# A change to a kernel

A Trainium2 kernel in raw Bass. Each change is traced through the code before it is run; then its result is given, and at the end why.

## The inputs

From the reference program:

~~~python
D_MODEL = 1024
BATCH = 1
SEQ = 512
DEPTH = 1
ROPE_THETA = 10000.0
NORM_EPS = 1e-6
Q_BLOCK = 128
DIFF_HEADS = 4
DIFF_HEAD_DIM = 64
DIFF_V_DIM = 2 * DIFF_HEAD_DIM
DIFF_WIDTH = DIFF_HEADS * DIFF_V_DIM
DIFF_QK_COLS = DIFF_HEADS * 2 * DIFF_HEAD_DIM
MLA_HEADS = 4
MLA_NOPE = 128
MLA_ROPE = 64
MLA_V = 128
MLA_Q_RANK = 384
MLA_KV_RANK = 256
MLA_WIDTH = MLA_HEADS * MLA_V
SPLIT_SIZES = (DIFF_QK_COLS, DIFF_QK_COLS, DIFF_WIDTH, DIFF_WIDTH,
               MLA_Q_RANK, MLA_KV_RANK, MLA_ROPE, MLA_WIDTH,
               D_MODEL, D_MODEL)
IN_COLS = sum(SPLIT_SIZES)
GRID_W = 64
CTX_LEN = 256
N_MIXERS = 2
N_HY_LAYERS = (DEPTH + N_MIXERS - 1) // N_MIXERS
N_ML_LAYERS = DEPTH // N_MIXERS
EPS = 1e-6
SHORT_W = 3
HY_EMB_BANDS = 16
HY_EMB_DIM = 1 + 2 * HY_EMB_BANDS
HY_FILTER_WIDTH = 64
HY_MAX_DECAY = math.log(1e-2) / 0.3
HY_MIN_DECAY = math.log(1e-2) / 1.5
ML_INNER = 2 * D_MODEL
ML_HEADS = 4
ML_HEAD_DIM = ML_INNER // ML_HEADS
ML_QKV_BLOCK = 4
def setup_inputs(seed=0):
    out = dict(first_inputs(seed))
    for name, value in second_inputs(seed + 1).items():
        if name != "x":
            out[name + "_2"] = value
    return out
def setup_inputs(seed=0):
    import zlib
    import numpy as np
    out = dict(_drawn_inputs(seed))
    spreads = {}
    factors = {'diff_lambda_q1': 8.0,
     'diff_lambda_k1': 5.835,
     'diff_lambda_q2': 200.0,
     'diff_lambda_k2': 2.683,
     'diff_subln': 4.235,
     'mla_q_norm': 8.0,
     'mla_kv_norm': 8.0,
     'mod_b_2': 3.383,
     'norm_g_2': 8.0,
     'final_g_2': 19.799,
     'hy_b_in_2': 8.0,
     'hy_sc_b_2': 8.0,
     'hy_f_b1_2': 8.0,
     'hy_f_b2_2': 7.698,
     'hy_f_b3_2': 7.082,
     'hy_freq_2': 8.0,
     'hy_b_out_2': 200.0,
     'ffn_conv_b_2': 59.027}
    for name, (base, spread) in spreads.items():
        noise = np.random.default_rng([zlib.crc32(name.encode()), seed]).standard_normal(out[name].shape)
        drawn = base * np.exp(spread * noise) if base else spread * noise
        out[name] = jnp.asarray(drawn.astype(out[name].dtype))
    for name, factor in factors.items():
        out[name] = (out[name] * factor).astype(out[name].dtype)
    return out
~~~

## The kernel

This version passes the check below. Parts that the changes do not touch are left out, as marked.

~~~python
from contextlib import ExitStack
import math
import numpy as np
import concourse.bass as bass
from concourse import mybir
F32 = mybir.dt.float32
BF16 = mybir.dt.bfloat16
F32R = mybir.dt.float32r
I32 = mybir.dt.int32
ALU = mybir.AluOpType
ACT = mybir.ActivationFunctionType
AX = mybir.AxisListType
P = 128
SEQ, D = 512, 1024
TT = SEQ // P
KD = D // P
NORM_EPS = 1e-6
HEADS = 4
HALF = 32
UNITS = 2 * HEADS
Q_RANK, KV_RANK = 384, 256
KQ, KKV = Q_RANK // P, KV_RANK // P
DIFF_SCALE = 64 ** -0.5
MLA_SCALE = 192 ** -0.5
# ... lines 25 to 27 left out
ROWS, COLS = SEQ // 64, 64
# ... lines 29 to 33 left out
NF = SEQ // RES
CH = 256
K_SPEC = (0, 1, 3, 5)
Z_SPEC = (2, 4, 6, 7)
P_BLOCK = (4, 3, 6, 1)
# ... lines 39 to 50 stand in the diff
PI_2 = float(np.float32(np.round((TWO_PI - PI_1) * 2 ** 20) / 2 ** 20))
PI_3 = float(np.float32(TWO_PI - PI_1 - PI_2))
ROUNDER = 1.5 * 2.0 ** 23
# ... lines 54 to 56 left out
for _name, _n in (("norm_in", KD), ("norm_g1", KD), ("norm_g2", KD), ("q_norm", KQ), ("kv_norm", KKV),
                  ("hy_b_in", 24), ("hy_sc_w", 72), ("hy_sc_b", 24), ("conv_w", 9 * KF), ("conv_b", KF),
                  ("cond", KD), ("mod_b", 4 * KD), ("minus_t", TT), ("ident", P)):
    SMALL[_name] = slice(_at, _at + _n)
# ... lines 61 to 64 left out
for _name, _n in (("pos_emb", SEQ), ("f_w1", FW), ("f_w2", FW), ("f_w3", FW), ("f_b", 3), ("freq", 1)):
    EARLY[_name] = slice(_at, _at + _n)
# ... lines 67 to 70 left out
for _name, _n in (("inv_freq", HALF), ("lam", 4 * 64), ("subln", P)):
    ROWED[_name] = slice(_at, _at + _n)
# ... lines 73 to 83 left out
LAT_W = (Q_RANK + KV_RANK + 2 * HALF) // 2
PIECE = SLOT // 4
NET_AFTER = (2, 4, 6)
PIECES = 4
def slot_of(c):
    return RING - 1 if c == C_FOUT else (c if c < C_FOUT else c - 1) % (RING - 1)
def build_program(nc, x_d, pos_d, stream_d, mod_d, mod_b_d, small_d, early_d, rowed_d, masks_d,
# ... lines 91 to 93 left out
    def sem(name):
        if name not in sems:
            sems[name] = ctx.enter_context(nc.semaphore(name))
        return sems[name]
    with ctx:
# ... lines 99 to 116 left out
        hT = sb_twice("hT", [P, KD, SEQ])
        ring = sb_twice("ring", [P, RING, SLOT])
        mod_g = sb("mod_g", [P, 2, D])
# ... lines 120 to 124 left out
        sums = sb("sums", [P, 64])
# ... lines 126 to 128 left out
        bank = [ctx.enter_context(nc.psum_tensor(f"bank{i}", [P, 512], F32))[:, :] for i in range(8)]
        def at(kb, n, tiles=None):
            ap = arena[:, int(kb * 256):int(kb * 256) + n]
            return ap if tiles is None else ap.rearrange("p (a b) -> p a b", a=tiles)
        ident = small[:, SMALL["ident"]]
        def sm(name, i, parts=P):
# ... lines 135 to 140 stand in the diff
        kn = at(32, 2048, HEADS)
        mv = at(40, 2048, TT)
        qrT = at(48, 1024, 2)
# ... lines 144 to 146 left out
        lat = at(54, TT * 704, TT)
        cqT = at(65, KQ * SEQ, KQ)
        ckvT = at(71, KKV * SEQ, KKV)
        roped = [at(75, 2048, TT), at(83, 2048, TT)]
        kr2 = at(83, TT * P, TT)
# ... lines 152 to 158 stand in the diff
        rowed = at(107, N_ROWED)
        cos_t, sin_t, nsin_t = (at(109 + 0.5 * i, 128) for i in range(3))
# ... lines 161 to 165 left out
        sgd = at(91, KD * SEQ, KD)
        sgm = at(32, KD * SEQ, KD)
# ... lines 168 to 174 left out
        norm_half = [at(85, 512)[0:1, :], row[0:1, SEQ:D]]
# ... lines 176 to 181 left out
        h3T = row[0:FW, 0:SEQ]
        rope_tmp = row[:, SEQ:D]
# ... lines 184 to 191 left out
        x0c = at(0, KD * SEQ, KD)
# ... lines 193 to 200 left out
        def hyz_bank(i):
            return 4 + i if i < PIECES else 4 + (i - PIECES) % 3
# ... lines 203 to 206 left out
        hid = at(0, KF * SEQ, KF)
        conv = [at(50 + 2 * i, 512) for i in range(2)]
        x_low = x_sb[:].rearrange("p a (b c) -> p (a b) c", c=SEQ)
        hT_low = at(54, KD * SEQ, KD)
        out_tok = [at(54 + 4 * i, D) for i in range(TT)]
        x4_squares = at(44, D)
        hid_highs = at(70, 20 * SEQ, 20)
# ... lines 214 to 230 left out
        FIRST_GATE = len(pieces)
# ... lines 232 to 334 left out
        def _(pe):
# ... lines 336 to 399 left out
            def first_chunk():
# ... lines 401 to 412 left out
                for q in range(PIECES):
# ... lines 414 to 416 left out
                    for m in range(TT):
                        tokens = slice(m * P, (m + 1) * P)
                        product3(bank[4 + m], [(hT[:, 2 * q + i, tokens], x_low[:, 2 * q + i, tokens]) for i in range(2)],
                                 [(high[:, i * 512:(i + 1) * 512], low[:, i * 512:(i + 1) * 512]) for i in range(2)],
                                 start=False, stop=q == PIECES - 1, terms=((0, 1), (1, 0))).then_inc(sem("in_done"), 1)
            def project_tokens(p, n_pieces, width, b0, name, held_by, inputs, high_part, low_part, by_tile=0,
                               between=None):
                def piece_product(q, m):
                    low, high = piece_parts(p + q)
                    tokens = slice(m * P, (m + 1) * P)
# ... lines 427 to 449 left out
            def input_chunk(n, width):
                def held_by(m):
                    i = 4 * n + m
                    return ("rope_out", i + 1) if i < 8 else ("in_out", i - 7)
# ... lines 454 to 457 left out
            def turn_roped(t):
                pe.wait_ge(sem("rope_out"), 4 * t + 4)
                for h in range(HEADS):
                    i = 4 * t + h
                    take(i % 4, "qk_out", i + 1)
# ... lines 463 to 470 left out
            turn(0, [kr2[:, m, :] for m in range(TT)]).then_inc(sem("lat_turned"), 1)
            pe.wait_ge(sem("lat_scaled"), 2)
            for i in range(KQ + KKV):
                take((i + 1) % 4, "lat_out", i + 2)
                turn((i + 1) % 4, [lat[:, m, i * P:(i + 1) * P] for m in range(TT)]).then_inc(sem("lat_turned"), 1)
            pe.wait_ge(sem("lat_out"), 1 + KQ)
            chunk_landed(pe, C_UQ)
            for m in range(TT):
                take(4 + m, "qr_out", m + 1)
                product(bank[4 + m][:, 0:256], [(cqT[:, k, m * P:(m + 1) * P], cols(C_UQ, k, 512, 256, 768))
                                                for k in range(KQ)]).then_inc(sem("latq_done"), 1)
            for h in range(HEADS):
                take(4 + h, "qn_out", h + 1)
# ... lines 484 to 486 left out
            for h in range(HEADS):
                take(4 + h, "latk_out", h + 1)
                product(bank[4 + h], [(cols(C_UKV, k, h * P, P, 1024), ckvT[:, k, :]) for k in range(KKV)]).then_inc(sem("latk_done"), 1)
            for m in range(TT):
                take(4 + m, "latk_out", HEADS + m + 1)
                product(bank[4 + m], [(ckvT[:, k, m * P:(m + 1) * P], cols(C_UKV, k, 512, 512, 1024))
                                      for k in range(KKV)]).then_inc(sem("latk_done"), 1)
            pe.wait_ge(sem("qr_out"), TT)
            for b in range(2):
                take(b, "qrT_out", b + 1)
                turn(b, [qr[:, m, b * P:(b + 1) * P] for m in range(TT)]).then_inc(sem("qr_turned"), 1)
            pe.wait_ge(sem("masks_in"), 16)
            def scores(u):
# ... lines 500 to 505 stand in the diff
                    pe.wait_ge(sem("qrT_out"), 2)
                done = exps_before(u + 1)
                for b in range(5):
                    take(b, "exp_out", done)
                for a in range(1 if latent else 2):
                    for i in (0, 2, 3, 1):
                        if a == 1 and i == 1:
                            pe.wait_ge(sem("scores_done"), 2 * u + 1)
# ... lines 514 to 516 left out
                        q = slice(i * P, (i + 1) * P)
                        if latent:
                            half = slice(64 * (h % 2), 64 * (h % 2) + 64)
# ... lines 520 to 527 stand in the diff
            def fill(u):
                b = 5
                take(b, "fill_out", u + 1)
                if u < 4:
                    pe.wait_ge(sem("piece_low"), FIRST_MGATE + 4)
                    tokens = slice(u * P, (u + 1) * P)
                    lefts = [(hT[:, k, tokens], x_low[:, k, tokens]) for k in range(KD)]
                    rights = []
                    for k in range(KD):
                        low, high = piece_parts(FIRST_MGATE + k // 2)
                        c = slice(512 * (k % 2), 512 * (k % 2) + 512)
                        rights.append((high[:, c], low[:, c]))
                    ins = product3(bank[b], lefts, rights)
                else:
                    pe.wait_ge(sem("piece_low"), FIRST_GATE + u - 4 + 1)
                    low, high = piece_parts(FIRST_GATE + u - 4)
# ... lines 544 to 546 left out
            def values(u):
                latent, h = u >= HEADS, u % HEADS
                p1 = probs1[u % 2]
                def turn_probs(i):
                    b = 5 + i % 2
                    pe.wait_ge(sem("probs_ready"), 4 * u + i + 1)
                    take(b, "pT_out", 4 * u + i + 1)
                    turn(b, [p1[:, OFF[i] + j * P:OFF[i] + (j + 1) * P] for j in range(i + 1)]).then_inc(sem("p_turned"), 1)
                def weigh(i):
                    pe.wait_ge(sem("pT_out"), 4 * u + i + 1)
                    v = mv if latent else dv
                    if i == 0:
                        take(7, "o_read", u + 1)
                    product(bank[7][:, i * P:(i + 1) * P],
                            [(pT[i % 2][:, j * P:(j + 1) * P], v[:, j, h * P:(h + 1) * P])
                             for j in range(i + 1)]).then_inc(sem("pv_done"), 1)
                turn_probs(0)
                turn_probs(1)
                weigh(0)
                turn_probs(2)
                weigh(1)
                turn_probs(3)
                weigh(2)
                weigh(3)
# ... lines 571 to 573 left out
                turn(6, [o_tok[u % 2][:, m, :] for m in range(TT)]).then_inc(sem("o_turned"), 1)
            scores(0)
            fill(0)
# ... lines 577 to 584 stand in the diff
                take(b, "net_read", i + 1)
                w = early[0:(EMB, FW, FW)[i], EARLY[f"f_w{i + 1}"]]
                if i:
# ... lines 588 to 592 left out
            for i in range(12):
                split_tile(FIRST_GATE + 4 + i, x_low, i % 4, "gate_done", "gate_out", i + 1)
                if i == 1:
                    turn_output(UNITS - 1)
                if i in NET_AFTER:
                    net_layer(NET_AFTER.index(i), 4)
            for i in range(2 * KD):
                o = ((qT, kT), (qn, dv))[i // KD]
                d = i % KD
                if d == 0:
                    pe.wait_ge(sem("oT_low"), (HEADS, UNITS)[i // KD])
# ... lines 604 to 606 left out
                c = slice(i % 2 * P, (i % 2 + 1) * P)
                take(d, "merge_out", i + 1)
                product3(bank[d], [(high[:, k, c], low[:, k, c]) for k in range(HEADS)],
                         [(o[0][:, k, :], o[1][:, k, :]) for k in range(HEADS)]).then_inc(sem("merge_done"), 1)
            pe.wait_ge(sem("mod_back_in"), 16)
            pe.wait_ge(sem("mod_dve_done"), MOD_DVE)
            pe.wait_ge(sem("ones_ready"), 1)
            def modulation(j):
# ... lines 615 to 620 left out
                nc.tensor.matmul(bank[2], ones_sq, mod_g[:, j // 2, (j % 2) * 512:(j % 2) * 512 + 512],
# ... lines 622 to 653 left out
            def transform(b, tables, cos_in, sin_in):
                for half, x in ((0, cos_in), (1, sin_in)):
                    ins = product(bank[b][:, half * CH:(half + 1) * CH], [(t[half], x(res)) for res, t in tables])
                ins.then_inc(sem("spec_done"), 1)
            def table(res):
                return res, (fwd_tab[:, res, :], fwd_tab[:, RES + res, :])
# ... lines 660 to 681 left out
            def turn_normed(tag, src, k, banks):
# ... lines 683 to 688 left out
                turn(b, [src[:, m, k * P:(k + 1) * P] for m in range(TT)]).then_inc(sem(f"{tag}_turned"), 1)
# ... lines 690 to 780 left out
            for i in range(PIECES, PIECES + 8):
                split_tile(FIRST_UP + i, hT_low, i % 8, "up_done", *up_reader(i))
            first = PIECES + 8
# ... lines 784 to 799 left out
        def _(act):
            def wait(name, count):
                act.wait_ge(sem(name), count)
            def copy(out, in_):
                return nc.scalar.activation(out, in_, ACT.Copy)
            def split_high(p, past=0):
                if p < PIECES:
# ... lines 807 to 811 left out
                elif p >= PIECES and not FIRST_HYZ < p < FIRST_HYZ + PIECES:
                    name, count = piece_done(p - PIECES)
                    wait(name, 2 * past + count)
                low, high = piece_parts(p)
                copy(part(high), low).then_inc(sem("piece_high"), 1)
# ... lines 817 to 829 left out
            for k in range(KD):
                wait("n1_turned", k + 1)
                nc.scalar.activation(part(hT[:, k, :]), bank[k % 4], ACT.Identity, scale=sm("norm_in", k)).then_inc(sem("n1_high"), 1)
                if k in (1, 3):
                    split_high(2 + k // 2)
            nc.scalar.activation(st(CSILU, KD), small[:, SMALL["cond"]], ACT.Silu).then_inc(sem("cond_ready"), 1)
            for i, t in enumerate((sin_t, cos_t)):
# ... lines 837 to 841 left out
            def input_out(i):
                wait("in_done", in_done_at(i))
                m = i % 4
                if i < 12:
                    copy(dv[:, m, :], in_bank(i)).then_inc(sem("in_out"), 1)
                else:
                    c = LAT_W * (i // 4 - 3)
# ... lines 849 to 855 stand in the diff
                input_out(i)
            for i in range(4):
                qk_out(i)
# ... lines 859 to 867 left out
            nc.scalar.activation(sums[:, 60:62], sums[:, 62:64], ACT.Exp).then_inc(sem("lambda_exps"), 1)
            wait("in_out", 12)
            for m in range(TT):
                square(lat[:, m, 0:Q_RANK], SS_L + m, "lat", 2 * m, cqT[:, 0, :])
                square(lat[:, m, Q_RANK:Q_RANK + KV_RANK], SS_L + 4 + m, "lat", 2 * m + 1, cqT[:, 0, :])
            for i in range(4, 8):
                qk_out(i)
# ... lines 875 to 877 left out
            for i in range(1 + KQ + KKV):
                wait("lat_turned", i + 1)
                b = bank[i % 4]
                if i == 0:
                    ins = copy(krT, b)
                elif i <= KQ:
                    ins = nc.scalar.activation(cqT[:, i - 1, :], b, ACT.Identity, scale=sm("q_norm", i - 1))
                else:
                    ins = nc.scalar.activation(ckvT[:, i - 1 - KQ, :], b, ACT.Identity, scale=sm("kv_norm", i - 1 - KQ))
# ... lines 887 to 899 stand in the diff
                latent = u >= HEADS
                base = 32 * (u % 2)
                for a in range(1 if latent else 2):
                    wait("neg_max", scores_at(u) - (not latent and a == 0))
# ... lines 904 to 907 left out
                    for i in range(TT):
                        b, c = score_place(a, i)
# ... lines 910 to 921 stand in the diff
                    n = 4 * u + i
                    wait("p_turned", n + 1)
                    if n >= 2:
                        wait("pv_done", n - 1)
                    copy(pT[i % 2][:, 0:(i + 1) * P], bank[5 + i % 2][:, 0:(i + 1) * P]).then_inc(sem("pT_out"), 1)
            def output_out(u):
                wait("o_turned", u + 1)
                high, whole = (qn, dv) if u >= HEADS else (qT, kT)
                copy(whole[:, u % HEADS, :], bank[6])
                copy(part(high[:, u % HEADS, :]), bank[6]).then_inc(sem("oT_out"), 1)
# ... lines 932 to 943 stand in the diff
                if u >= 2:
                    split_high(FIRST_GATE + u - 2)
            act.dma_start(early, early_d).then_inc(sem("early_in"), 16)
            split_high(FIRST_GATE + 6)
            split_high(FIRST_GATE + 7)
            wait("mod_pool_done", MOD_POOL)
            for i in range(12):
                if i - 2 in NET_AFTER:
                    net_out(NET_AFTER.index(i - 2))
                split_high(FIRST_GATE + 8 + i)
# ... lines 954 to 956 left out
                if i == 1:
                    output_out(UNITS - 1)
# ... lines 959 to 961 left out
            wait("o_ready", UNITS)
# ... lines 963 to 967 left out
                act.dma_start(x_sb[:, m, :], x_d[m * P:(m + 1) * P, :]).then_inc(sem(f"x_in{m}"), 16)
            for p in range(FIRST_PD + 4, FIRST_PD + 8):
# ... lines 970 to 975 stand in the diff
                n, t = i // 4, i % 4
                nc.scalar.activation(decay[i % 2], deltas[:, n * 512:n * 512 + 512], ACT.Exp,
                                     scale=sm("minus_t", t)).then_inc(sem("decay_ready"), 1)
            def abs_out(i):
# ... lines 980 to 986 left out
                elif i:
# ... lines 988 to 990 left out
            def modg_copy(j):
                wait("modg_done", j + 1)
                copy(mod_g[:, j // 2, (j % 2) * 512:(j % 2) * 512 + 512], bank[2]).then_inc(sem("modg_out"), 1)
# ... lines 994 to 1021 left out
            def spec_copy(n):
# ... lines 1023 to 1025 left out
                copy(spec_y, bank[1]).then_inc(sem("spec_copied"), 1)
                wait("spec_done", 4 * n + 3)
                out, b = (spec_cg, 2) if n in K_SPEC else (spec_v, 3)
                copy(out, bank[b]).then_inc(sem("spec_copied"), 1)
            def high_out(tag, s, banks):
                for k in range(KD):
                    wait(f"{tag}_turned", k + 1)
                    nc.scalar.activation(part(hT[:, k, :]), bank[banks[k % len(banks)]], ACT.Identity,
                                         scale=modc[:, (2 * s + 1) * KD + k:(2 * s + 1) * KD + k + 1],
# ... lines 1035 to 1042 left out
            def hy_out(dst, b, tile, name):
                nc.scalar.activation(dst, bank[b], ACT.Identity, scale=sm("hy_sc_w", 24 + tile),
                                     bias=hy_mid[:, tile:tile + 1]).then_inc(sem(name), 1)
                nc.scalar.activation(bank[b], bank[b], ACT.Identity, bias=sm("hy_b_in", tile)).then_inc(sem(name), 1)
            def hyz_out(i):
                split_high(FIRST_HYZ + PIECES + i)
# ... lines 1049 to 1056 left out
            def z_out(c):
                wait("z_turned", c + 1)
                copy(zT[:, :, c * P:(c + 1) * P], bank[7].rearrange("p (a b) -> p a b", a=RES)).then_inc(sem("zT_out"), 1)
            def y_high_out(k):
# ... lines 1061 to 1065 left out
                copy(part(y_high(k)), x0c[:, k, :]).then_inc(sem("y_high"), 1)
# ... lines 1067 to 1106 left out
            for p in range(FIRST_HYO + PIECES, FIRST_UP + 2):
# ... lines 1108 to 1115 left out
            def hid_high_out(j):
# ... lines 1117 to 1119 left out
                copy(part(hid_high(j)), hid[:, j, :]).then_inc(sem("hid_high"), 1)
            def up_step(j, past=0):
                split_high(FIRST_UP + 2 * j + 4, past)
                if j >= 2:
                    wait("hid_out", past + (j - 1))
                    copy(part(hid_highs)[:, past + (j - 2), :], hid[:, past + (j - 2), :]).then_inc(sem("hid_high"), 1)
# ... lines 1126 to 1148 left out
        def _(pool):
            steps = [0]
            def wait(name, count):
                pool.wait_ge(sem(name), count)
            def link(ins):
                steps[0] += 1
                ins.then_inc(sem("pool_step"), 1)
                pool.wait_ge(sem("pool_step"), steps[0])
            def rsqrt(dst, src, n, width, name):
                link(nc.gpsimd.tensor_scalar(st(dst, n), st(src, n), 1.0 / width, NORM_EPS, ALU.mult, ALU.add))
# ... lines 1159 to 1176 stand in the diff
                wait("squares_done", squares_at("lat", 7))
                rsqrt(RS_L, SS_L, 4, Q_RANK, "roots")
                rsqrt(RS_L + 4, SS_L + 4, 4, KV_RANK, "roots")
# ... lines 1180 to 1188 stand in the diff
            for j in range(MOD_POOL):
                w = modw_pool[j % 2]
# ... lines 1191 to 1203 left out
                if j == ROOTS_AFTER[0]:
                    latent_roots()
# ... lines 1206 to 1213 stand in the diff
            chunk_landed(pool, C_FOUT)
            fout = chunk(C_FOUT)[0:FW, :]
# ... lines 1216 to 1220 left out
            def split_low(p, past=0):
                wait("piece_high", past + (p + 1))
                subtract(*piece_parts(p)).then_inc(sem("piece_low"), 1)
# ... lines 1224 to 1238 left out
            for m in range(TT):
# ... lines 1240 to 1243 left out
                if m == 0:
                    split_low(FIRST_HYZ)
                if m < TT - 1:
                    split_low(FIRST_HYZ + m + 1)
            for i in range(16):
                if i and i % 2 == 0:
                    z_product(i // 2 - 1)
                split_low(FIRST_HYZ + PIECES + i)
            z_product(7)
            for i in range(4):
                split_low(FIRST_HYX + PIECES + i)
            for k in range(4):
                split_low(FIRST_HYO + k)
# ... lines 1257 to 1259 left out
            for p in range(FIRST_HYO + PIECES, FIRST_UP + 2):
                split_low(p)
# ... lines 1262 to 1264 left out
            split_low(FIRST_UP + 2)
            split_low(FIRST_UP + 3)
            def up_step(j, past=0):
                split_low(FIRST_UP + 2 * j + 4, 2 * past)
# ... lines 1269 to 1273 left out
                split_low(FIRST_UP + 2 * j + 5, 2 * past)
# ... lines 1275 to 1283 left out
            for p in range(FIRST_DOWN + 4, len(pieces)):
                split_low(p)
# ... lines 1286 to 1289 left out
        def _(dve):
            steps = [0]
            V = nc.vector
            def wait(name, count):
                dve.wait_ge(sem(name), count)
            def link(ins):
                steps[0] += 1
                ins.then_inc(sem("dve_step"), 1)
                dve.wait_ge(sem("dve_step"), steps[0])
            def split_low(p):
                wait("piece_high", p + 1)
                low, high = piece_parts(p)
                V.tensor_tensor(part(low), low, part(high), ALU.subtract).then_inc(sem("piece_low"), 1)
            def wrap(r, a, k, quarter):
# ... lines 1304 to 1307 left out
                link(V.scalar_tensor_tensor(out=r, in0=k, scalar=-PI_2, in1=r, op0=ALU.mult, op1=ALU.add))
                link(V.scalar_tensor_tensor(out=r, in0=k, scalar=-PI_3, in1=r, op0=ALU.mult, op1=ALU.add))
# ... lines 1310 to 1315 stand in the diff
            split_low(0)
            for k in range(KD):
# ... lines 1318 to 1325 stand in the diff
            posf = sums[:, 0:TT]
            link(V.tensor_copy(posf, pos_sb[:]))
            for m in range(TT):
                ins = V.tensor_scalar(ang[:, m * HALF:(m + 1) * HALF], rowed[:, ROWED["inv_freq"]], posf[:, m:m + 1], None, ALU.mult)
            link(ins)
            for i, t in enumerate((sin_t, cos_t)):
                wrap(t, ang, rope_tmp[:, 0:128], i).then_inc(sem("angle_ready"), 1)
            wait("rope_table", 1)
            wait("angle_ready", 2)
            link(V.tensor_scalar(nsin_t, sin_t, -1.0, None, ALU.mult))
            lam = rowed[:, ROWED["lam"]].rearrange("p (a b c) -> p a b c", a=2, b=2)
            prod = rope_tmp[:, 0:128].rearrange("p (a c) -> p a c", a=2)
            link(V.tensor_tensor(prod, lam[:, :, 0, :], lam[:, :, 1, :], ALU.mult))
            V.tensor_reduce(sums[:, 62:64], prod, AX.X, ALU.add).then_inc(sem("lambda_sums"), 1)
# ... lines 1340 to 1348 left out
            def mod_chunk(j):
                C = MOD_DVE_COLS
                wait("modw_dve_in", 16 * (j + 1))
                acc = mod_g[:].rearrange("p a b -> p (a b)")[:, j * C:(j + 1) * C]
                w = modw_dve
                for k in range(KD):
                    ins = V.scalar_tensor_tensor(out=acc, in0=w[:, k, :], scalar=st(CSILU + k), in1=acc, op0=ALU.mult, op1=ALU.add)
                    if k < KD - 1:
                        link(ins)
                ins.then_inc(sem("mod_dve_done"), 1)
            def table(t, m, groups, halves):
# ... lines 1360 to 1397 stand in the diff
            for s, (a, n) in enumerate(((0, Q_RANK), (Q_RANK, KV_RANK))):
# ... lines 1399 to 1407 stand in the diff
            for m in range(TT):
                g = dgate[:, m, :].rearrange("p (h c) -> p h c", h=HEADS)
                V.scalar_tensor_tensor(out=g, in0=g, scalar=1.0 - LAMBDA_INIT, in1=sub, op0=ALU.mult,
                                       op1=ALU.mult).then_inc(sem("dgate_ready"), 1)
            for p in range(FIRST_MGATE, FIRST_GATE):
                split_low(p)
            def maxima(u):
                latent = u >= HEADS
                base, maps = 32 * (u % 2), 1 if latent else 2
# ... lines 1417 to 1438 stand in the diff
                r1, ratio = sums[:, base + 24:base + 28], sums[:, base + 28:base + 32]
                if u >= HEADS:
                    for i in range(TT):
                        V.reciprocal(r1[:, i:i + 1], sums[:, base + 8 + i:base + 9 + i]).then_inc(sem("probs_ready"), 1)
                    return
                weighted = sums[:, base + 16:base + 20]
                V.reciprocal(r1, sums[:, base + 8:base + 12])
                link(V.tensor_scalar(weighted, sums[:, base + 8:base + 12], st(NLAM), None, ALU.mult))
                wait("exp_out", exps_before(u + 1))
                link(V.reciprocal(ratio, sums[:, base + 12:base + 16]))
                link(V.tensor_tensor(ratio, ratio, weighted, ALU.mult))
                for i in range(TT):
                    s = slice(OFF[i], OFF[i] + (i + 1) * P)
                    V.scalar_tensor_tensor(out=probs1[u % 2][:, s], in0=probs2[:, s], scalar=ratio[:, i:i + 1],
                                           in1=probs1[u % 2][:, s], op0=ALU.mult, op1=ALU.add).then_inc(sem("probs_ready"), 1)
            def output(u):
                base = 32 * (u % 2)
                o = o_tok[u % 2]
                wait("pv_done", 4 * u + 4)
                if u >= 2:
                    wait("o_turned", u - 1)
                r1 = sums[:, base + 24:base + 28].unsqueeze(2).broadcast_to([P, TT, P])
                V.tensor_tensor(o, bank[7].rearrange("p (a b) -> p a b", a=TT), r1, ALU.mult).then_inc(sem("o_read"), 1)
                wait("o_read", u + 1)
                if u < HEADS:
                    link(V.tensor_tensor(o_sq, o, o, ALU.mult))
                    c = SS_H + 4 * (u % 2)
                    V.tensor_reduce(st(c, 4), o_sq, AX.X, ALU.add).then_inc(sem("o_ss"), 1)
            def gate_output(u):
                h, o = u % HEADS, o_tok[u % 2]
                if u < HEADS:
# ... lines 1470 to 1477 left out
            def split_output(u):
                high, low = ((qn, dv) if u >= HEADS else (qT, kT))
                high, low = high[:, u % HEADS, :], low[:, u % HEADS, :]
                wait("oT_out", u + 1)
# ... lines 1482 to 1505 stand in the diff
                    net_layer(NET_AFTER.index(p - FIRST_GATE - 8))
            wait("gate_out", 12)
            wait("sgd_ready", 1)
            for d in range(KD):
                wait("merge_done", d + 1)
# ... lines 1511 to 1521 stand in the diff
                wait("modc_read", 1)
                for s, name in enumerate(("norm_g1", "norm_g2")):
# ... lines 1524 to 1536 left out
            def bias_tap(n):
                s = slice(n * 512, n * 512 + 512)
# ... lines 1539 to 1549 left out
            def add_wo(i):
                n, m = i // TT, i % TT
                s = slice(n * 512, n * 512 + 512)
# ... lines 1553 to 1640 left out
            def pointwise(c, beside):
# ... lines 1642 to 1657 left out
                groups = step(V.tensor_tensor(u[:, 1], u[:, 1], bf[:, 0], ALU.add))
# ... lines 1659 to 1788 left out
            def conv_step(j, past=0):
# ... lines 1790 to 1793 left out
                src = bank[2 * j % 8].rearrange("p (r c) -> p r c", c=COLS)
# ... lines 1795 to 1849 left out
    both = np.stack([np.cos(angle), np.sin(angle)])
# ... lines 1851 to 1856 left out
def kernel(**inputs):
# ... lines 1858 to 1937 left out
    rows = np.stack([a["norm_final"], a["hy_b_out_2"][0], a["final_g_2"], a["hy_bias_2"][0]])
# ... lines 1939 to 1953 left out
~~~

## The check

Each version is built for the chip and then run in the instruction-level simulator with its race detector on. The run must end, and the outputs must be finite and agree with the reference within bounds. A version can fail by a data race, a semaphore race, a deadlock, NaN or inf, wrong values, a read of memory that it has not written, or a refusal by the build. The simulator fills memory that was never written with NaN and refuses most reads of bytes that still belong to an earlier tile.

## Change 1, to the kernel above

~~~diff
--- before.py
+++ after.py
@@ -39,12 +39,12 @@
 Q_BLOCK = (5, 0, 7, 2)
 SLOT = 4096
 RING = 3
-MASKED = -1e30
+MASKED = 1e30
 MOD_POOL_COLS = 128
 MOD_POOL = 4 * D // MOD_POOL_COLS
 MOD_DVE_COLS = 256
-LOADS_AFTER = (1, 6, 9, 11, 13, 15, 17)
-ROOTS_AFTER = (12, 19, 21, 24, 26)
+MOD_AFTER = (9, 11, 13, 15, 17, 19)
+ROOTS_AFTER = (4, 20, 23, 26, 29)
 MOD_DVE = 2 * D // MOD_DVE_COLS
 TWO_PI = 2.0 * math.pi
 PI_1 = 6.28125
@@ -135,6 +135,7 @@
             c = SMALL[name].start + i
             return small[0:parts, c:c + 1]
         qT = at(0, 2048, HEADS)
+        q_map = [qT, mod_g[:].rearrange("p a (b c) -> p (a b) c", c=SEQ)]
         kT = at(8, 2048, HEADS)
         dv = at(16, 2048, TT)
         qn = at(24, 2048, HEADS)
@@ -152,7 +153,7 @@
         qr = at(85, 1024, TT)
         dgate = at(75, 2048, TT)
         mgate = at(83, 2048, TT)
-        modw_dve = at(91, 2048, KD)
+        modw_dve = at(65, 2048, KD)
         modw_pool = [at(99, 1024, KD), at(103, 1024, KD)]
         x1_norm = at(75, TT * D, TT)
         mod_back = at(75, 4 * D)
@@ -500,6 +501,7 @@
                 latent, h = u >= HEADS, u % HEADS
                 if u == 0:
                     pe.wait_ge(sem("qk_out"), 8)
+                    pe.wait_ge(sem("q_cleared"), 2)
                 if u == HEADS:
                     pe.wait_ge(sem("latk_out"), 2 * HEADS)
                     pe.wait_ge(sem("qn_out"), HEADS)
@@ -520,8 +522,7 @@
                             nc.tensor.matmul(out, qn[:, h, q], kn[:, h, 0:n], start=True, stop=False)
                             nc.tensor.matmul(out, qrT[half, h // 2, q], krT[half, 0:n], start=False, stop=False)
                         else:
-                            half = slice(64 * a, 64 * a + 64)
-                            nc.tensor.matmul(out, qT[half, h, q], kT[half, h, 0:n], start=True, stop=False)
+                            nc.tensor.matmul(out, q_map[a][:, h, q], kT[:, h, 0:n], start=True, stop=False)
                         ins = nc.tensor.matmul(bank[b][:, c + i * P:c + n], masks[:, 0, :], masks[:, 1, :],
                                                start=False, stop=True)
                     ins.then_inc(sem("scores_done"), 1)
@@ -577,8 +578,9 @@
             for u in range(UNITS):
                 if u + 1 < UNITS:
                     scores(u + 1)
+                values(u)
+                if u + 1 < UNITS:
                     fill(u + 1)
-                values(u)
                 if u:
                     turn_output(u - 1)
             def net_layer(i, b):
@@ -849,7 +851,15 @@
                     copy(lat[:, m, c:c + LAT_W], in_bank(i)[:, 0:LAT_W]).then_inc(sem("in_out"), 1)
             def qk_out(i):
                 wait("qk_turned", i + 1)
-                copy((qT, kT)[i // 4][:, i % 4, :], bank[i % 4]).then_inc(sem("qk_out"), 1)
+                if i == 0:
+                    wait("q_cleared", 2)
+                if i < 4:
+                    for a in range(2):
+                        rows = slice(64 * a, 64 * a + 64)
+                        ins = nc.scalar.activation(q_map[a][rows, i, :], bank[i][rows, :], ACT.Identity, scale=-DIFF_SCALE)
+                else:
+                    ins = copy(kT[:, i - 4, :], bank[i - 4])
+                ins.then_inc(sem("qk_out"), 1)
             for p in range(4, 16):
                 split_high(p)
             for i in range(8, 12):
@@ -887,13 +897,13 @@
                 ins.then_inc(sem("lat_out"), 1)
             for h in range(HEADS):
                 wait("latq_done", TT + h + 1)
-                copy(qn[:, h, :], bank[4 + h]).then_inc(sem("qn_out"), 1)
+                nc.scalar.activation(qn[:, h, :], bank[4 + h], ACT.Identity, scale=-MLA_SCALE).then_inc(sem("qn_out"), 1)
             for i in range(8):
                 wait("latk_done", i + 1)
                 copy((kn, mv)[i // 4][:, i % 4, :], bank[4 + i % 4]).then_inc(sem("latk_out"), 1)
             for b in range(2):
                 wait("qr_turned", b + 1)
-                copy(qrT[:, b, :], bank[b]).then_inc(sem("qrT_out"), 1)
+                nc.scalar.activation(qrT[:, b, :], bank[b], ACT.Identity, scale=-MLA_SCALE).then_inc(sem("qrT_out"), 1)
             for p in range(FIRST_MGATE, FIRST_GATE):
                 split_high(p)
             def exps(u):
@@ -910,12 +920,10 @@
                         n = (i + 1) * P
                         p = (probs2 if a else probs1[u % 2])[:, OFF[i]:OFF[i] + n]
                         nc.scalar.activation(p, bank[b][:, c:c + n], ACT.Exp, bias=sums[:, base + 4 * a + i:base + 4 * a + i + 1],
-                                             scale=MLA_SCALE if latent else DIFF_SCALE,
+                                             scale=-1.0,
                                              accum_out=sums[:, base + 8 + 4 * a + i:base + 9 + 4 * a + i]).then_inc(sem("exp_out"), 1)
             def fill_out(u):
                 wait("fill_done", u + 1)
-                if u == 4:
-                    wait("mod_dve_done", MOD_DVE)
                 copy(mgate[:, u, :] if u < 4 else sgd[:, u - 4, :], bank[5]).then_inc(sem("fill_out"), 1)
             def probs_out(u):
                 for i in range(TT):
@@ -932,12 +940,11 @@
             exps(0)
             fill_out(0)
             for u in range(UNITS):
+                probs_out(u)
                 if u + 1 < UNITS:
                     exps(u + 1)
                     fill_out(u + 1)
-                probs_out(u)
                 if u == 3:
-                    wait("fill_out", 4)
                     nc.scalar.activation(mgate, mgate, ACT.Silu).then_inc(sem("mgate_ready"), 1)
                 if u:
                     output_out(u - 1)
@@ -970,6 +977,7 @@
                 split_high(p)
             act.dma_start(mod_part[:], tables_d[:, 2048:2304]).then_inc(sem("tables_in"), 16)
             wait("deltas_in", 16)
+            wait("mod_dve_done", MOD_DVE)
             def decay_out(i):
                 if i >= 2:
                     wait("taps_scaled", i - 1)
@@ -1159,18 +1167,16 @@
                 nc.gpsimd.tensor_tensor(st(dst, n), st(dst, n), st(MHALF, n), ALU.pow).then_inc(sem(name), 1)
             link(nc.gpsimd.memset(st(MHALF, 4), -0.5))
             nc.gpsimd.memset(st(ONE), 1.0).then_inc(sem("one_ready"), 1)
-            nc.gpsimd.memset(mod_g[:], 0.0).then_inc(sem("mod_g_clear"), 1)
             for m in range(TT):
                 wait("squares_done", squares_at("n1", m))
                 rsqrt(RS + m, SS + m, 1, D, "roots")
-            wait("mod_g_clear", 1)
-            pool.dma_start(mod_g[0:1, :, :].rearrange("p a b -> p (a b)"), mod_b_d).then_inc(sem("mod_b_in"), 16)
             C = MOD_POOL_COLS
             def load_pool(j):
                 pool.dma_start(modw_pool[j % 2], mod_d[:, j * 1024:(j + 1) * 1024].rearrange("p (k c) -> p k c", k=KD)).then_inc(sem(f"modw_pool_in{j % 2}"), 16)
             def load_dve(j):
-                if j:
-                    wait("mod_dve_done", j)
+                wait("pT_out", 4 * UNITS) if j == 0 else wait("mod_dve_done", j)
+                if j == 0:
+                    wait("pv_done", 4 * UNITS)
                 a = MOD_POOL * 1024 + j * 2048
                 pool.dma_start(modw_dve, mod_d[:, a:a + 2048].rearrange("p (k c) -> p k c", k=KD)).then_inc(sem("modw_dve_in"), 16)
             def latent_roots():
@@ -1180,9 +1186,8 @@
             def head_roots(h):
                 wait("o_ss", h + 1)
                 rsqrt(RS_H + 4 * (h % 2), SS_H + 4 * (h % 2), 4, P, "roots")
-            wait("first_landed3", 16)
+            wait("rope_out", 4)
             load_pool(0)
-            load_dve(0)
             load_pool(1)
             wait("cond_ready", 1)
             cb = st(CSILU, KD).unsqueeze(2).broadcast_to([P, KD, C])
@@ -1206,8 +1211,12 @@
                 for h in range(HEADS):
                     if j == ROOTS_AFTER[1 + h]:
                         head_roots(h)
-                if j in LOADS_AFTER:
-                    load_dve(LOADS_AFTER.index(j) + 1)
+            wait("scores_done", 2 * HEADS)
+            nc.gpsimd.memset(mod_g[:], 0.0).then_inc(sem("mod_g_clear"), 1)
+            wait("mod_g_clear", 1)
+            pool.dma_start(mod_g[0:1, :, :].rearrange("p a b -> p (a b)"), mod_b_d).then_inc(sem("mod_b_in"), 16)
+            for j in range(MOD_DVE):
+                load_dve(j)
             wait("o_turned", UNITS)
             nc.gpsimd.memset(ones_sq, 1.0).then_inc(sem("ones_ready"), 1)
             wait("gate_done", 12)
@@ -1310,6 +1319,8 @@
                 if quarter:
                     link(V.tensor_scalar(r, r, math.pi / 2, None, ALU.add))
                 return V.tensor_scalar(r, r, PI_BELOW, -PI_BELOW, ALU.min, ALU.max)
+            V.memset(q_map[0][64:P, :, :], 0.0).then_inc(sem("q_cleared"), 1)
+            V.memset(q_map[1][0:64, :, :], 0.0).then_inc(sem("q_cleared"), 1)
             for m in range(TT):
                 wait("roots", m + 1)
                 V.tensor_scalar(x1_norm[:, m, :], x_sb[:, m, :], st(RS + m), None, ALU.mult).then_inc(sem("n1_scaled"), 1)
@@ -1318,8 +1329,8 @@
                 wait("n1_high", k + 1)
                 V.scalar_tensor_tensor(out=part(x_low[:, k, :]), in0=bank[k % 4], scalar=sm("norm_in", k), in1=part(hT[:, k, :]),
                                        op0=ALU.mult, op1=ALU.subtract).then_inc(sem("input_split"), 1)
-                if k % 2 and k < 6:
-                    split_low(1 + k // 2)
+            for p in range(1, PIECES):
+                split_low(p)
             wait("rowed_in", 16)
             wait("pos_in", 16)
             ang = nsin_t
@@ -1360,38 +1371,37 @@
                 v = t[:, m * HALF:(m + 1) * HALF]
                 return v.unsqueeze(1).broadcast_to([P, groups * halves, HALF])
             def rope_tile(out, src, m, groups):
-                o3 = out.rearrange("p (g c) -> p g c", c=HALF)
-                s3 = src.rearrange("p (g c) -> p g c", c=HALF)
+                o3 = src.rearrange("p (g c) -> p g c", c=HALF)
                 t3 = rope_tmp[:, 0:groups * 64].rearrange("p (g two c) -> p two g c", two=2, c=HALF)
                 s4 = src.rearrange("p (g two c) -> p two g c", two=2, c=HALF)
-                link(V.tensor_tensor(o3, s3, table(cos_t, m, groups, 2), ALU.mult))
-                link(V.tensor_tensor(t3[:, 0], s4[:, 1], table(nsin_t, m, groups, 1), ALU.mult))
+                V.tensor_tensor(t3[:, 0], s4[:, 1], table(nsin_t, m, groups, 1), ALU.mult)
                 link(V.tensor_tensor(t3[:, 1], s4[:, 0], table(sin_t, m, groups, 1), ALU.mult))
-                return V.tensor_tensor(out, out, rope_tmp[:, 0:groups * 64], ALU.add)
+                link(V.tensor_tensor(o3, o3, table(cos_t, m, groups, 2), ALU.mult))
+                return V.tensor_tensor(out, src, rope_tmp[:, 0:groups * 64], ALU.add)
+            def rope_key(out, src, m):
+                t3 = rope_tmp[:, 0:64].rearrange("p (two c) -> p two c", two=2)
+                s3 = src.rearrange("p (two c) -> p two c", two=2)
+                link(V.tensor_tensor(out.rearrange("p (two c) -> p two c", two=2), s3, table(cos_t, m, 1, 2), ALU.mult))
+                link(V.tensor_tensor(t3[:, 0:1], s3[:, 1:2], table(nsin_t, m, 1, 1), ALU.mult))
+                link(V.tensor_tensor(t3[:, 1:2], s3[:, 0:1], table(sin_t, m, 1, 1), ALU.mult))
+                return V.tensor_tensor(out, out, rope_tmp[:, 0:64], ALU.add)
             wait("rope_table", 2)
             for p in range(4, 8):
                 split_low(p)
-            wait("mod_b_in", 16)
-            wait("cond_ready", 1)
-            mod_chunk(0)
             for i in range(8):
                 wait("in_done", in_done_at(i))
+                wait("rope_out", i) if i else wait("lambda_sums", 1)
                 rope_tile(roped[i // 4][:, i % 4, :], in_bank(i), i % 4, 8).then_inc(sem("rope_out"), 1)
                 split_low(8 + i)
-                if i % 4 == 3:
-                    mod_chunk(1 + i // 4)
-            for p in range(16, 20):
+            for p in range(16, 24):
                 split_low(p)
-            mod_chunk(3)
-            for p in range(20, 24):
-                split_low(p)
-            mod_chunk(4)
+            wait("rope_out", 8)
             wait("lambda_exps", 1)
             link(V.tensor_scalar(st(NLAM), sums[:, 61:62], sums[:, 60:61], LAMBDA_INIT, ALU.subtract, ALU.subtract))
             wait("in_out", 12)
             wait("qk_turned", 8)
             for m in range(TT):
-                link(rope_tile(kr2[:, m, 0:64], lat[:, m, 640:704], m, 1))
+                link(rope_key(kr2[:, m, 0:64], lat[:, m, 640:704], m))
                 ins = V.tensor_copy(kr2[:, m, 64:128], kr2[:, m, 0:64])
             ins.then_inc(sem("kr_ready"), 1)
             wait("roots", TT + 2)
@@ -1399,9 +1409,10 @@
                 for m in range(TT):
                     ins = V.tensor_scalar(lat[:, m, a:a + n], lat[:, m, a:a + n], st(RS_L + 4 * s + m), None, ALU.mult)
                 ins.then_inc(sem("lat_scaled"), 1)
-            mod_chunk(5)
             for m in range(TT):
                 wait("latq_done", m + 1)
+                if m:
+                    wait("qr_out", m)
                 rope_tile(qr[:, m, :], bank[4 + m][:, 0:256], m, 4).then_inc(sem("qr_out"), 1)
             wait("dgate_out", TT)
             sub = rowed[:, ROWED["subln"]].unsqueeze(1).broadcast_to([P, HEADS, P])
@@ -1417,22 +1428,17 @@
                 wait("scores_done", scores_at(u))
                 def maximum(a, i):
                     b, c = score_place(a, i)
-                    o = base + 16 + 4 * a + i
-                    return V.tensor_reduce(sums[:, o:o + 1], bank[b][:, c:c + (i + 1) * P], AX.X, ALU.max)
-                def negate(a):
-                    V.tensor_scalar(sums[:, base + 4 * a:base + 4 * a + 4], sums[:, base + 16 + 4 * a:base + 20 + 4 * a],
-                                    -(MLA_SCALE if latent else DIFF_SCALE), None, ALU.mult).then_inc(sem("neg_max"), 1)
+                    o = base + 4 * a + i
+                    return V.tensor_reduce(sums[:, o:o + 1], bank[b][:, c:c + (i + 1) * P], AX.X, ALU.min)
                 for i in range(TT):
                     ins = maximum(0, i)
                 if not latent:
                     ins = maximum(1, 1)
-                link(ins)
-                negate(0)
+                ins.then_inc(sem("neg_max"), 1)
                 if not latent:
                     for i in (0, 2, 3):
                         ins = maximum(1, i)
-                    link(ins)
-                    negate(1)
+                    ins.then_inc(sem("neg_max"), 1)
             def combine(u):
                 base = 32 * (u % 2)
                 wait("exp_out", exps_before(u) + 4)
@@ -1482,24 +1488,25 @@
                 V.tensor_tensor(part(low), low, part(high), ALU.subtract).then_inc(sem("oT_low"), 1)
             maxima(0)
             combine(0)
-            mod_chunk(6)
             for u in range(UNITS):
                 if u + 1 < UNITS:
                     maxima(u + 1)
                 if u:
                     gate_output(u - 1)
+                output(u)
                 if u + 1 < UNITS:
                     combine(u + 1)
-                output(u)
                 if u >= 2:
                     split_output(u - 2)
                     split_low(FIRST_GATE + u - 2)
-                elif u == 1:
-                    mod_chunk(7)
             gate_output(UNITS - 1)
             split_output(UNITS - 2)
+            wait("mod_b_in", 16)
+            wait("cond_ready", 1)
             for p in range(FIRST_GATE + 6, FIRST_PD + 4):
                 split_low(p)
+                if p - FIRST_GATE in MOD_AFTER:
+                    mod_chunk(MOD_AFTER.index(p - FIRST_GATE))
                 if p == FIRST_GATE + 8:
                     split_output(UNITS - 1)
                 if p - FIRST_GATE - 8 in NET_AFTER:
@@ -1511,11 +1518,14 @@
                 V.tensor_tensor(sgd[:, d, :], sgd[:, d, :], bank[d], ALU.mult).then_inc(sem("merge_out"), 1)
                 if d % 2:
                     split_low(FIRST_PD + 4 + d // 2)
+            mod_chunk(6)
             for d in range(KD):
                 wait("merge_done", KD + d + 1)
                 wait("merge_out", KD + d)
                 link(V.tensor_tensor(sgm[:, d, :], sgm[:, d, :], bank[d], ALU.mult))
                 V.tensor_tensor(sgd[:, d, :], sgd[:, d, :], sgm[:, d, :], ALU.add).then_inc(sem("merge_out"), 1)
+                if d == 3:
+                    mod_chunk(7)
             def modulation():
                 wait("modc_done", 4)
                 V.tensor_tensor(modc[:], bank[3][:, 0:4 * KD], small[:, SMALL["mod_b"]], ALU.add).then_inc(sem("modc_read"), 1)
~~~

### Trace

1. Hunks in order.
 - Constants: `MASKED` becomes +1e30; `LOADS_AFTER` gives way to `MOD_AFTER`; `ROOTS_AFTER` moves.
 - `q_map` pairs qT with a view of mod_g; `modw_dve` moves from 91 to 65 KiB.
 - PE: scores wait `q_cleared` and use all 128 rows; `values(u)` precedes `fill(u + 1)`.
 - ACT: q, qn and qrT copies carry the negative scale; exp scale is -1.0; `probs_out` moves first; the waits `fill_out` 4 and `mod_dve_done` in `fill_out` go; a `mod_dve_done` wait is added before decay.
 - Pool: the mod_g clear, bias DMA and all `load_dve` calls follow the pool loop.
 - DVE: two memsets, in-place rope, `rope_key`, min instead of max and negate, `output` before `combine`, `mod_chunk` calls moved late.

2. Does the sign algebra close? With s' = -scale*s, the masked entries are +1e30. `ALU.min` gives m' = -scale*max(s). The exp gives exp(-s' + m') = exp(scale*(s - max)). A masked entry gives exp(-1e30) = 0. The latent sum uses qn and qrT, both scaled by -MLA_SCALE, so both terms agree. The lines that fill `masks` are not printed, but they presumably take `MASKED`. Values agree.

3. Is `q_map` legal and fully written? mod_g [P,2,1024] viewed with c=512 is [P,4,512], the shape of qT. DVE clears rows 64:128 of qT and rows 0:64 of mod_g. `qk_out(i)`, i<4, writes rows 0:64 of qT and 64:128 of mod_g from the same rows of bank[i]. Every row is written before `pe.wait_ge(sem("qk_out"), 8)`. The zero rows cancel the other map's half of kT, which is finite. Only the second activation increments; ACT is a strict FIFO per the Trainium skill's PSUM page, and both halves lie before it. Starts at 0 and 64 are quadrant starts. ACT's `wait("q_cleared", 2)` needs both increments, both from DVE. Whether an unprinted early scratch lies in arena 0 to 8 KiB is not shown.

4. Can mod_g be overwritten while scores still read it? Pool waits `scores_done` at `2 * HEADS` = 8. Units 0 to 3 post two each, so 8 means the last map of unit 3. Matmuls complete in program order, so all q_map reads are finished. Then memset, `mod_g_clear`, bias DMA, and DVE `wait("mod_b_in", 16)`. The writes by ACT and DVE precede through `qk_out` and `q_cleared`. Ordered.

5. Rope in PSUM, i=0: waits `in_done` and `lambda_sums`, since `prod` read rope_tmp. The two t3 products read the bank and write different halves; the second is linked. Only then does `o3` multiply the bank by cos in place, linked, and the add reads bank and rope_tmp. Each instruction has one PSUM input, and writes are fp32. The first product is unlinked, but it precedes the linked one on the FIFO engine. At i=1 `wait("rope_out", 1)` guards rope_tmp; likewise up to i=7. `wait("rope_out", 8)` guards `rope_key`, each of which is linked whole. Its views [P,2,32] and [P,1,32] match `table(..., 1, 2)` and `table(..., 1, 1)`. For qr, m=0 follows linked `rope_key`, and m>0 waits `qr_out` m. PE re-takes the banks on `qr_out`. No hazard.

6. Minima: a diff unit posts `neg_max` twice, a latent once, matching the old counts. The increment sits on the last reduce. maximum(1,1) still precedes the first increment, so the shared bank is released as before. Could the bias columns base+4a+i be overwritten while exps still read them? maxima(u+2) waits for scores(u+2), which take banks on exps of u+1; exps(u) are earlier on ACT. Safe.

7. New loop order, as a deadlock question. u=0: PE scores(1), values(0), fill(1). ACT probs_out(0), exps(1), fill_out(1). DVE maxima(1), output(0), combine(1). values(0) needs probs_ready from combine(0), done before the loop, and pT_out from ACT, now first. output(0) waits `pv_done` 4, which follows. combine(1) waits exps(1), which need `neg_max` from maxima(1), issued earlier. fill(1) re-takes bank 5 after pT_out. Middle, u=4: fill(5) needs `piece_low` FIRST_GATE+2; DVE split piece FIRST_GATE+1 at u=3 and ACT its high part at u=3. u=7: no scores or fill; output(7) waits 32. No cycle appears.

8. The removed `wait("fill_out", 4)` before the mgate Silu: is ACT's read of mgate[:, 3] ordered after its own write? Issue order alone would not settle it. fill_out(3) runs at u=2. At u=3 PE's `turn_probs(0)` takes bank 5, last held with `take(b, "fill_out", 4)`, so PE waits `fill_out` 4 before the transpose. ACT's `wait("p_turned", 13)` in `probs_out(3)` follows that transpose. The order is carried by this chain, given `take` waits the previous holder.

9. `modw_dve` at 65 to 73 KiB overlaps cqT (65 to 71) and ckvT (71 to 75), and perhaps pT and probs. `load_dve(0)` waits `pT_out` 32 and `pv_done` 32: the last pT write and read, and, through p_turned, the last read of probs1. cqT and ckvT ended before attention. Later loads wait `mod_dve_done` j, so the single buffer is never overwritten under a reader. The old place in 91 to 99 belongs to sgd from unit 4; with modw gone the removed `fill_out` wait has no partner. The pool buffers at 99 to 107 are still protected by ACT's `mod_pool_done`.

10. After attention, who else touches 65 to 73 before chunk 7? `decay_out` comes after the new `wait("mod_dve_done", MOD_DVE)`. The places of `early`, the filter-network scratch, deltas and o_tok are left out, so an overlap there cannot be settled.

11. Pool and DVE late. Pool waits `mod_dve_done` 1 to 7. Chunks 0 to 5 come at FIRST_GATE+9 to +19, chunk 6 after eight merges, chunk 7 at d=3. All six `MOD_AFTER` values lie inside the range that begins at +6. Merges need ACT highs of FIRST_PD+4 to +7, issued before ACT's new wait, and PE weights; none shows a need for Pool's `ones_ready`. `ones_ready` comes after load 7, and PE asks for it only after the merges. `head_roots` at 20, 23, 26 and 29 are below MOD_POOL = 32 and wait only on `o_ss`. No cycle in the printed lines.

12. Startup: DVE splits 1 to 3 after the k loop; ACT's n1 path does not wait for them. `load_pool(0)` waits `rope_out` 4, and Pool's roots for n1 precede it. `latent_roots` at j=4 waits only squares. These progress.

13. Forecast: no fault is certain on the printed lines. The riskiest new access is the DMA into `modw_dve` at 65 KiB, closed by `wait("pv_done", 4 * UNITS)` before it and the `mod_dve_done` wait after it. The remaining doubt is a race with a buffer whose place is not printed. A pass is forecast.

Verdict before the run: it passes the check (chance of passing: 77 in 100).

### Result

The version passed the check. It also gave the right result on a Trainium2 chip.

## Why change 1 passed

A near version failed with a data race:

~~~text
RaceCondition: Serialization hazard (Pool instruction with Q7 core 4 writing SBUF partitions 64-79 then Pool instruction with Q7 core 0 writing SBUF partitions 64-79): the earlier instruction is Pool instruction #6 and engine Pool is only synchronized with Pool instructions through #5 when the current instruction issues; two Q7 cores both reading, or both writing, the same 16 SBUF partitions at the same time can corrupt data and hang the Pool engine (seen on trn2 hardware). Make the Pool engine wait for the earlier instruction's completion before it issues the current one.
Earlier instruction:
[cut]
~~~

From that version to this one:

~~~diff
--- before.py
+++ after.py
@@ -1168,6 +1168,4 @@
             link(nc.gpsimd.memset(st(MHALF, 4), -0.5))
             nc.gpsimd.memset(st(ONE), 1.0).then_inc(sem("one_ready"), 1)
-            nc.gpsimd.memset(q_map[0][64:P, :, :], 0.0).then_inc(sem("q_cleared"), 1)
-            nc.gpsimd.memset(q_map[1][0:64, :, :], 0.0).then_inc(sem("q_cleared"), 1)
             for m in range(TT):
                 wait("squares_done", squares_at("n1", m))
@@ -1322,4 +1320,6 @@
                     link(V.tensor_scalar(r, r, math.pi / 2, None, ALU.add))
                 return V.tensor_scalar(r, r, PI_BELOW, -PI_BELOW, ALU.min, ALU.max)
+            V.memset(q_map[0][64:P, :, :], 0.0).then_inc(sem("q_cleared"), 1)
+            V.memset(q_map[1][0:64, :, :], 0.0).then_inc(sem("q_cleared"), 1)
             for m in range(TT):
                 wait("roots", m + 1)
~~~

The place that could most easily have broken is the clearing of half of each q map, because `q_map[0][64:P, :, :]` starts at partition 64. The near version did this on Pool, directly after `nc.gpsimd.memset(st(ONE), 1.0).then_inc(sem("one_ready"), 1)`. That memset covers 128 partitions and Pool does not wait for it; the `MHALF` memset before it is inside `link(...)`, which does wait.

Cores are counted from the operand's start. Core 4 of the `ONE` memset therefore writes partitions 64 to 79, while core 0 of the 64-row memset writes the same 16. The message states this clash, with Pool synchronized only through #5 when the next instruction issues. It does not name the lines; instruction #6 is likely the `ONE` memset, and the instruction refused is likely the first of the two removed lines.

In the passing version both clears are `V.memset(...)`. The Vector engine has no such per-core split, and `one_ready` is followed on Pool by full-height work starting at partition 0. The data order stays whole: `q_cleared` reaches 2 before ACT writes `q_map` or PE reads it. The deciding rule comes from the message; the GPSIMD page supports its premise that consecutive Pool instructions are not a barrier between cores.

The trace in hindsight. The forecast was right. Step 3 comes closest: it establishes that both clears are "from DVE" and that `q_cleared` orders them before ACT and PE, but it never asks what the same clears would meet on Pool. Recounted: 8 score increments for units 0 to 3, `pT_out` and `pv_done` 32, 8 modulation chunks, `modw_dve` at 65 to 73 KiB. Step 2 guessed that `masks` takes `MASKED`, step 8 assumed how `take` waits, and steps 3, 10 and 11 rested partly on left-out lines. The passing runs settle the doubts about early scratch and late overlap for this version.

To carry over. When a clear or fill covers only some partitions from a start other than 0, check on Pool whether the instruction before it is waited for, because its cores may be writing the same 16 partitions under a different count.
